# A change to a kernel

A Trainium2 kernel in Tile. Each change is traced through the code before it is run; then its result is given, and at the end why.

## The inputs

From the reference program:

~~~python
D_MODEL = 1024
BATCH = 1
SEQ = 256
DEPTH = 2
GRID_W = 64
CTX_LEN = 256
EPS = 1e-6
N_HEADS = 8
N_KV_HEADS = 2
HEAD_DIM = 64
GQA_GROUP = N_HEADS // N_KV_HEADS
WINDOW = 128
BLOCK = 128
ROPE_BASE = 10000.0
Q_DIM = N_HEADS * HEAD_DIM
KV_DIM = N_KV_HEADS * HEAD_DIM
FNET_GROUPS = 4
FNET_GROUP_DIM = 128
FNET_WIDTH = FNET_GROUPS * FNET_GROUP_DIM
CONV_DIM = 512
CONV_K = 3
N_BRANCH = 3
Q_OFF = 0
K_OFF = Q_OFF + Q_DIM
V_OFF = K_OFF + KV_DIM
F_OFF = V_OFF + KV_DIM
CX_OFF = F_OFF + FNET_WIDTH
CB_OFF = CX_OFF + CONV_DIM
CC_OFF = CB_OFF + CONV_DIM
GATE_OFF = CC_OFF + CONV_DIM
IN_DIM = GATE_OFF + N_BRANCH * D_MODEL
D_FF = 2816
N_EXPERTS = 8
TOP_K = 2
D_EXPERT = 3584
N_DENSE = (DEPTH + 1) // 2
N_MOE = DEPTH // 2
kernel_name = "hybrid_gated_parallel_dit_block"
_drawn_inputs = setup_inputs
def setup_inputs(seed: int = 0) -> dict:
    key = jax.random.key(seed)
    ks = jax.random.split(key, 32)
    D = D_MODEL
    nrm = lambda k, shape, s: jax.random.normal(k, shape, jnp.float32) * s
    gain = lambda k: 1.0 + nrm(k, (DEPTH, D), 0.05)
    return {
        "x": nrm(ks[0], (BATCH, SEQ, D), 1.0),
        "c": nrm(ks[1], (BATCH, D), 1.0),
        "ctx": nrm(ks[2], (BATCH, CTX_LEN, D), 1.0),
        "c_ctx": nrm(ks[3], (D,), 1.0),
        "w_mod": nrm(ks[4], (DEPTH, D, 6 * D), 0.5 * D ** -0.5),
        "b_mod": nrm(ks[5], (DEPTH, 6 * D), 0.02),
        "g_pre_mix": gain(ks[6]),
        "g_post_mix": gain(ks[7]),
        "g_pre_ffn": gain(ks[8]),
        "g_post_ffn": gain(ks[9]),
        "w_in": nrm(ks[10], (DEPTH, D, IN_DIM), D ** -0.5),
        "attn_sink": nrm(ks[11], (DEPTH, N_HEADS), 0.5),
        "w_conv": nrm(ks[12], (DEPTH, CONV_K, CONV_DIM), CONV_K ** -0.5),
        "w_attn_o": nrm(ks[13], (DEPTH, Q_DIM, D), Q_DIM ** -0.5),
        "w_fnet": nrm(ks[14], (DEPTH, FNET_WIDTH, D), FNET_WIDTH ** -0.5),
        "w_conv_out": nrm(ks[15], (DEPTH, CONV_DIM, D), CONV_DIM ** -0.5),
        "w_o": nrm(ks[16], (DEPTH, D, D), D ** -0.5),
        "w_ff_gate": nrm(ks[17], (N_DENSE, D, D_FF), D ** -0.5),
        "w_ff_up": nrm(ks[18], (N_DENSE, D, D_FF), D ** -0.5),
        "w_ff_down": nrm(ks[19], (N_DENSE, D_FF, D), D_FF ** -0.5),
        "w_router": nrm(ks[20], (N_MOE, D, N_EXPERTS), D ** -0.5),
        "b_router": nrm(ks[21], (N_MOE, N_EXPERTS), 0.01),
        "w_exp_gate": nrm(ks[22], (N_MOE, N_EXPERTS, D, D_EXPERT), D ** -0.5),
        "w_exp_up": nrm(ks[23], (N_MOE, N_EXPERTS, D, D_EXPERT), D ** -0.5),
        "w_exp_down": nrm(ks[24], (N_MOE, N_EXPERTS, D_EXPERT, D), D_EXPERT ** -0.5),
    }
def setup_inputs(seed=0):
    import zlib
    import numpy as np
    out = dict(_drawn_inputs(seed))
    spreads = {}
    factors = {'attn_sink': 26.134, 'b_router': 4.465}
    for name, (base, spread) in spreads.items():
        noise = np.random.default_rng([zlib.crc32(name.encode()), seed]).standard_normal(out[name].shape)
        drawn = base * np.exp(spread * noise) if base else spread * noise
        out[name] = __import__('jax').numpy.asarray(drawn.astype(out[name].dtype))
    for name, factor in factors.items():
        out[name] = (out[name] * factor).astype(out[name].dtype)
    return out
~~~

## The kernel

This version passes the check below. Parts that the changes do not touch are left out, as marked.

~~~python
from contextlib import ExitStack
from collections import deque
import concourse.bass as bass
import concourse.tile as tile
from concourse import mybir
from concourse._compat import with_exitstack
F32 = mybir.dt.float32
F32R = mybir.dt.float32r
BF16 = mybir.dt.bfloat16
I32 = mybir.dt.int32
AF = mybir.ActivationFunctionType
OP = mybir.AluOpType
AX = mybir.AxisListType
D = 1024
KD = 8
EPS = 1e-6
NE = 8
# ... lines 18 to 21 left out
CAP = 128
Z_Q, Z_K, Z_V, Z_F, Z_CX, Z_CB, Z_CC, Z_G = 0, 4, 5, 6, 10, 14, 18, 22
FF_PARTS = (8, 8, 6)
SM = {}
_off = 0
for _n, _w in (("cc", 16), ("bmod", 96), ("g", 64), ("wconv", 24), ("sink", 16), ("brt", 8), ("wr", 64), ("erev", 8)):
    SM[_n] = (_off, _off + _w)
    _off += _w
# ... lines 30 to 96 stand in the diff
    PSUM = bass.MemoryType.PSUM
    def pool(name, bufs=1, side=None, space=None):
        kw = {"side": side} if side else {}
        if space is not None:
            kw["space"] = space
        return tc.tile_pool(name=name, bufs=bufs, **kw)
    cst = ctx.enter_context(pool("cst"))
    dense = ExitStack()
    hp = dense.enter_context(pool("hp"))
    mp = dense.enter_context(pool("mp"))
    ps_a = ctx.enter_context(pool("ps_a", 4, space=PSUM))
    ps_d = ctx.enter_context(pool("ps_d", 2, space=PSUM))
    ps_t = ctx.enter_context(pool("ps_t", 2, space=PSUM))
    ctx.enter_context(tc.manual_schedule())
    def bank(kind="a"):
        p = {"a": ps_a, "d": ps_d, "t": ps_t}[kind]
        return p.tile([128, 512], F32, name="bk" + kind, tag="bk" + kind)
    sm = cst.tile([128, SM_W], F32)
    nc.sync.dma_start(out=sm, in_=a["small"])
    ident = cst.tile([128, 128], F32)
    nc.sync.dma_start(out=ident, in_=a["ident"])
    x0s = ctx.enter_context(ExitStack())
# ... lines 119 to 127 left out
    sil = cst.tile([128, KD, 2], F32)
    nc.scalar.activation(out=sil, in_=smv("cc", "p (k s) -> p k s", s=2), func=AF.Silu)
    silr = mp.tile([128, 2, D], F32, name="silr")
    for s, nm in enumerate(("c", "cctx")):
        src = a[nm]
        nc.gpsimd.dma_start(out=silr[:, s], in_=bass.AP(tensor=src.tensor, offset=src.offset, ap=[[0, 128], [1, D]]))
    nc.scalar.activation(out=silr, in_=silr, func=AF.Silu)
    junk = mp.tile([128, D], F32, name="junk")
    modc = [cst.tile([128, 6, 2, KD], F32, name=f"modc{l}") for l in range(2)]
    Scol = {}
    Hcol = {}
    GG = {}
    for l, w in ((0, 1), (0, 2), (1, 1), (1, 2)):
        Scol[l, w] = modc[l][:, 1 if w == 1 else 4]
        Hcol[l, w] = modc[l][:, 0 if w == 1 else 3]
    late = [None]
    def mod_finish(l, v, ns, ks, src=None):
        d = modc[l][:, v, :ns, ks]
        n = ks.stop - ks.start
        nc.vector.tensor_add(d, d if src is None else src, bmod[:, l, v, None, ks].to_broadcast([128, ns, n]))
        gi = {1: 0, 2: 1, 4: 2, 5: 3}.get(v)
        if gi is not None:
            g = gcol[:, gi, l, None, ks].to_broadcast([128, ns, n])
            if v in (1, 4):
                nc.vector.scalar_tensor_tensor(d, d, 1.0, g, op0=OP.add, op1=OP.mult)
            else:
                nc.vector.tensor_mul(d, d, g)
    def mod_unit(l, v, m, ns, form):
        def go(t):
            for s in range(ns):
                nc.vector.scalar_tensor_tensor(junk, t, 1.0, silr[:, s], op0=OP.mult, op1=OP.mult,
                                               accum_out=modc[l][:, v, s, m:m + 1])
            if m == 7:
                mod_finish(l, v, ns, slice(0, 8))
                if form != "col":
                    mod_rows(l, v, ns, form)
        return go
    def mod_rows(l, v, ns, name):
        GG[l, v] = (mp if l == 0 else late[0]).tile([128, ns, D], F32, name=name, tag=name)
        def diag(s, c):
# ... lines 168 to 171 left out
            def mm():
                p = bank("t")
                nc.tensor.matmul(p, lhsT=ones, rhs=dg.rearrange("p j c -> p (j c)"), start=True, stop=True)
                evac(GG[l, v][:, s, c * 512:c * 512 + 512], p)
            defer(1, mm)
        for i, (s, c) in enumerate([(s, c) for s in range(ns) for c in range(2)]):
            defer(1 + 2 * i, lambda s=s, c=c: diag(s, c))
    pend = []
    def defer(n, fn):
        pend.append([n, fn])
    def tick():
        due = []
        for e in pend:
            e[0] -= 1
            if e[0] <= 0:
                due.append(e)
        for e in due:
            pend.remove(e)
            e[1]()
    def flush():
        while pend:
            tick()
    flip = [0]
    def evac(o, i):
        flip[0] ^= 1
        if flip[0]:
            nc.scalar.copy(o, i)
        else:
            nc.vector.tensor_copy(o, i)
# ... lines 201 to 251 stand in the diff
        nc.tensor.matmul(p, lhsT=ll, rhs=rh, start=False, stop=last)
    def fm_tile(p, w, nk, XH, XL, tok, c0=0, width=128):
        wh, wl = (u[:, :nk * width].rearrange("p (k c) -> p k c", c=width) for u in w)
        for k in range(nk):
# ... lines 256 to 297 stand in the diff
            u.append(a["wao"][l, mpair])
            u.append(a["wfn"][l, mpair])
            u.append(a["wco"][l, mpair])
            for m in (2 * mpair, 2 * mpair + 1):
                for b in range(3):
                    u.append(a["win"][l, Z_G + b * 8 + m])
        return u
    weave(layer_units(0), mods(0, [(2, 2, "gg"), (3, 2, "col"), (4, 2, "col")]))
    for i in range(8):
        ws.add(a["wo"][0, i])
    ff_units = []
    m0 = 0
    for n in FF_PARTS:
        for m in range(m0, m0 + n):
            ff_units += [a["wfg"][m], a["wfu"][m]]
        for m in range(m0, m0 + n):
            ff_units.append(a["wfd"][m])
        m0 += n
    weave(ff_units, mods(0, [(5, 2, "gg")]) + mods(1, [(0, 2, "col"), (1, 2, "col")]))
    weave(layer_units(1), mods(1, [(2, 1, "gg1"), (3, 1, "gg3"), (4, 1, "gg4"), (5, 1, "gg2")]))
# ... lines 318 to 357 stand in the diff
        nonlocal hH, hL
        last = l == 1
        nt = ntok // 128
        order = z_order(l)
        bes = ExitStack()
        bp = bes.enter_context(pool(f"br{l}"))
        at = bp.tile([128, 4, ntok], F32, name="at")
        co = bp.tile([128, 4, ntok], F32, name="co")
        ses = ExitStack()
        sp = ses.enter_context(pool(f"at{l}"))
        qH = sp.tile([128, 4, ntok], F32R, name="qH")
        qL = sp.tile([128, 4, ntok], F32R, name="qL")
# ... lines 370 to 377 left out
        def rope(dst):
            p = bank("t")
            nc.tensor.matmul(p[:, :256], lhsT=rot, rhs=dst, start=True, stop=True)
            t1 = sp.tile([128, 256], F32, name="rt", tag="rt", bufs=2)
            nc.vector.tensor_mul(t1, p[:, :256], cs[:, 1])
# ... lines 383 to 391 stand in the diff
            yv = y.rearrange("p (s n) -> p s n", n=256)
            nc.vector.scalar_tensor_tensor(yv[:, :, 1:], uv[:, :, :255], wconv[:, l, c, 0:1], yv[:, :, 1:],
# ... lines 394 to 400 stand in the diff
                z = sp.tile([128, 512], F32, name="zt", tag="zt", bufs=2)
                nc.scalar.activation(out=z[:, :n], in_=p[:, :n], func=AF.Copy, scale=0.125 if i < Z_K else 1.0)
                def rest():
                    if i == Z_V:
                        p = bank("t")
                        for t in range(4):
                            nc.tensor.transpose(p[:, t * 128:(t + 1) * 128], z[:, t * 128:(t + 1) * 128], ident)
                        evac(vT, p.rearrange("p (t c) -> p t c", c=128))
# ... lines 409 to 412 left out
                    else:
                        split_act(qH[:, i], qL[:, i], z[:, :ntok])
                defer(1, rest)
            elif i < Z_CX:
                evac(fz[0][:, i - Z_F], p[:, :ntok])
            elif i < Z_CB:
                cx = sp.tile([128, ntok], F32, name="cx", tag="cx", bufs=2)
# ... lines 420 to 429 stand in the diff
            fm_tile(p[:, :n], ws.next(), KD, hH, hL, slice(0, n))
            z_done(i, p)
            tick()
        fz = [None]
        if last:
# ... lines 435 to 445 stand in the diff
        else:
            for i in order[:6]:
                z_tile(i, "a")
        def attention():
            batches = [(0, 0), (0, 1)] + ([] if last else [(1, 0), (1, 1)])
            P = {}
            def geom(b):
                s, qt = b
                k0, nk = (0, 4) if s == 0 else (2, 2)
                return s, qt, k0, nk, slice(s * 256 + qt * 128, s * 256 + qt * 128 + 128)
            def scores(b, kv):
                s, qt, k0, nk, tk = geom(b)
                rows = slice(kv * 64, kv * 64 + 64)
                keys = slice(k0 * 128, (k0 + nk) * 128)
                mx = sp.tile([128, 4], F32, name="mx", tag="mx", bufs=2)
                sl = []
                for j in range(4):
                    p = bank("a")
                    sc = p[:, :nk * 128]
# ... lines 465 to 469 left out
                    sl.append(sc)
                return sl, mx
            def soft(b, kv, st):
                s, qt, k0, nk, tk = geom(b)
                sl, mx = st
                sk = sink[:, l, kv * 4:kv * 4 + 4]
                nm = sp.tile([128, 4], F32, name="nm", tag="nm", bufs=2)
                den = sp.tile([128, 4], F32, name="den", tag="den", bufs=2)
                es_ = sp.tile([128, 4], F32, name="es", tag="es", bufs=2)
                nc.vector.tensor_tensor(mx, mx, sk, op=OP.max)
                nc.vector.tensor_scalar(nm, mx, -1.0, None, op0=OP.mult)
                nc.vector.tensor_add(es_, sk, nm)
                p = sp.tile([128, 4, 512], F32, name="P", tag="P", bufs=2)
                P[b, kv] = p
                for j in range(4):
                    nc.scalar.activation(out=p[:, j, :nk * 128], in_=sl[j], func=AF.Exp, bias=nm[:, j:j + 1],
                                         accum_out=den[:, j:j + 1])
                nc.scalar.activation(out=es_, in_=es_, func=AF.Exp)
# ... lines 488 to 494 stand in the diff
                def tr(kt):
                    for kv in range(2):
                        p = bank("t")
                        for j in range(4):
                            nc.tensor.transpose(p[:, j * 128:(j + 1) * 128], P[b, kv][:, j, kt * 128:(kt + 1) * 128],
                                                ident)
                        t = sp.tile([128, 512], F32, name="PT", tag="PT", bufs=4)
                        evac(t, p)
                        PT[kt, kv] = t
                def mm(kt):
                    for kv in range(2):
                        r = slice(kv * 64, kv * 64 + 64)
                        nc.tensor.matmul(o[r, :], lhsT=vT[:, k0 + kt, r], rhs=PT[kt, kv],
                                         start=(kt == 0), stop=(kt == nk - 1))
                tr(0)
                for kt in range(nk):
                    if kt + 1 < nk:
                        tr(kt + 1)
                    mm(kt)
                nc.scalar.copy(at[:, :, tk], o.rearrange("p (j t) -> p j t", t=128))
            st = scores(batches[0], 0)
            soft(batches[0], 0, st)
            yield
            for n, b in enumerate(batches):
                st = scores(b, 1)
                soft(b, 1, st)
                yield
                st = None
                if n + 1 < len(batches):
                    st = scores(batches[n + 1], 0)
# ... lines 525 to 539 left out
        for _ in att:
# ... lines 541 to 543 left out
        es = ExitStack()
# ... lines 545 to 585 left out
        mes = ExitStack()
        mgp = mes.enter_context(pool(f"mg{l}"))
        mgH = mgp.tile([128, KD, ntok], F32R, name="mgH")
        mgL = mgp.tile([128, KD, ntok], F32R, name="mgL")
        allt = slice(0, ntok)
        with pool(f"gs{l}") as sp:
            for mpair in range(4):
                wb = [ws.next() for _ in range(3)]
                for mm in range(2):
                    m = 2 * mpair + mm
                    acc = sp.tile([128, ntok], F32, name="acc", tag="acc")
                    for b, (bH, bL) in enumerate(((atH, atL), (fnH, fnL), (coH, coL))):
                        pg = bank("a")[:, :ntok]
                        fm_tile(pg, ws.next(), KD, hH, hL, allt)
                        sg = sp.tile([128, ntok], F32, name="sg", tag="sg", bufs=2)
                        nc.scalar.activation(out=sg, in_=pg, func=AF.Sigmoid)
                        py = bank("d")[:, :ntok]
                        fm_tile(py, wb[b], 4, bH, bL, allt, c0=mm * 128, width=256)
# ... lines 604 to 607 left out
                            nc.vector.tensor_add(acc, acc, sg)
                    split_act(mgH[:, m], mgL[:, m], acc)
                    tick()
        flush()
        es.close()
# ... lines 613 to 623 stand in the diff
        def wo_mm(p, w, u, t):
            wh, wl = (v.rearrange("p (k c) -> p k c", c=512) for v in w)
            tok = slice(t * 128, t * 128 + 128)
            for k2 in range(2):
                k = u * 2 + k2
# ... lines 629 to 669 stand in the diff
        gg = GG[0, 5] if (0, 5) in GG else None
        with pool("ffn") as fp:
            f = fp.tile([128, 4, D], F32, name="f")
            hes = ExitStack()
            fp = hes.enter_context(pool("hid"))
            m0 = 0
            for part, n in enumerate(FF_PARTS):
                hdH = fp.tile([128, 8, 512], F32R, name="hdH", tag="hdH")
                hdL = fp.tile([128, 8, 512], F32R, name="hdL", tag="hdL")
                def hidden(i, pg, pu):
                    sg = fp.tile([128, 512], F32, name="fsg", tag="fsg", bufs=2)
                    nc.scalar.activation(out=sg, in_=pg, func=AF.Silu)
                    nc.vector.tensor_mul(sg, sg, pu)
# ... lines 683 to 698 stand in the diff
                    fm_tile(pu, ws.next(), KD, hH, hL, slice(0, 512))
                    hidden(i, pg, pu)
                    tick()
                    i += 1
                def down(p, w, i, t, c):
                    tok = slice(t * 128, t * 128 + 128)
                    sl = slice(c * 512, c * 512 + 512)
                    wh, wl = w
                    nc.tensor.matmul(p, lhsT=hdH[:, i, tok], rhs=wh[:, sl], start=(i == 0), stop=False)
                    nc.tensor.matmul(p, lhsT=hdL[:, i, tok], rhs=wh[:, sl], start=False, stop=False)
                    nc.tensor.matmul(p, lhsT=hdH[:, i, tok], rhs=wl[:, sl], start=False, stop=(i == n - 1))
                if part < 2:
                    pf = [[bank("a"), None] for _ in range(4)]
                    for t, kd in enumerate("ddtt"):
                        pf[t][1] = bank(kd)
                    for i in range(n):
                        w = ws.next()
# ... lines 716 to 718 left out
                    for t in range(4):
                        for c in range(2):
                            d = f[:, t, c * 512:c * 512 + 512]
                            if part == 0:
                                evac(d, pf[t][c])
# ... lines 724 to 726 left out
            flush()
            hH = hp.tile([128, KD, 512], F32R, name="hH", tag="hH")
            hL = hp.tile([128, KD, 512], F32R, name="hL", tag="hL")
            gg = GG[0, 5]
# ... lines 731 to 739 stand in the diff
                for i in range(n):
                    if t == 0:
# ... lines 742 to 760 stand in the diff
            tail.append(rest)
    mixing(0, 512)
    dense_ffn()
    mixing(1, 256)
    xr = xres[0]
    dense.close()
# ... lines 767 to 773 stand in the diff
    nc.vector.memset(onesb, 1.0)
    trib = cst.tile([128, 128], BF16)
    nc.vector.memset(trib, 1.0)
    nc.gpsimd.affine_select(out=trib, in_=trib, pattern=[[1, 128]], compare_op=OP.is_gt, fill=0.0, base=0,
# ... lines 778 to 780 left out
    f = mo.tile([128, 2, D], F32, name="fm")
    lg = mo.tile([128, 2, NE], F32, name="lg")
    gate = mo.tile([128, 2, NE], F32, name="gate")
    mask = mo.tile([128, 2, NE], F32, name="mask")
    maskh = mo.tile([128, 2, NE], BF16, name="maskh")
    rank = mo.tile([128, 2, NE], F32, name="rank")
    nc.vector.memset(f, 0.0)
# ... lines 788 to 794 stand in the diff
            hf = sp.tile([128, KD, 128], F32, name="hf", tag="hf")
            for c in range(2):
                p = bank("t")
                for j in range(4):
                    k = c * 4 + j
                    nc.tensor.transpose(p[:, j * 128:(j + 1) * 128], xn[:, k * 128:(k + 1) * 128], ident)
                evac(hf[:, 4 * c:4 * c + 4], p.rearrange("p (k c) -> p k c", c=128))
            p = bank("d")
            for k in range(KD):
                nc.tensor.matmul(p[:, :NE], lhsT=hf[:, k], rhs=wr[:, k], start=(k == 0), stop=(k == KD - 1))
            nc.vector.tensor_add(lg[:, t], p[:, :NE], smv("brt"))
        def small(n, w=NE, dt=F32):
            return sp.tile([128, 2, w], dt, name=n)
        erev = smv("erev")[:, None, :].to_broadcast([128, 2, NE])
        oh = []
        mv = []
        for r in range(2):
# ... lines 812 to 814 left out
            nc.vector.tensor_tensor(e, lg, m.to_broadcast([128, 2, NE]), op=OP.is_equal)
# ... lines 816 to 818 left out
            nc.vector.tensor_tensor(e, e, b.to_broadcast([128, 2, NE]), op=OP.is_equal)
            mv.append(m)
# ... lines 821 to 880 left out
    def experts(stream, which, base):
# ... lines 882 to 893 left out
        todo = []
# ... lines 895 to 912 left out
        def gemm_up(p, xH, xL):
            for h in range(2):
                wh, wl = (v.rearrange("p (k c) -> p k c", c=512) for v in stream.next())
# ... lines 916 to 930 left out
        def downs(pv):
# ... lines 932 to 936 left out
            for h in range(2):
                wh, wl = (v.rearrange("p (k c) -> p k c", c=D) for v in stream.next())
                for k2 in range(2):
                    kk = 2 * h + k2
                    for c in range(2):
                        sl = slice(c * 512, c * 512 + 512)
                        fst, lst = j == 0 and kk == 0, j == NJ - 1 and kk == 3
                        nc.tensor.matmul(py[c], lhsT=hH_[:, kk], rhs=wh[:, k2, sl], start=fst, stop=False)
                        nc.tensor.matmul(py[c], lhsT=hL_[:, kk], rhs=wh[:, k2, sl], start=False, stop=False)
                        nc.tensor.matmul(py[c], lhsT=hH_[:, kk], rhs=wl[:, k2, sl], start=False, stop=lst)
            if j == NJ - 1:
                combine(e, down.pop(e), pv["pr"])
        nxt = None
        for n, e in enumerate(which):
            for j in range(NJ):
                pg = bank("a")
                gemm_up(pg, pr[0], pr[1])
                if prev is not None:
                    transposes(prev)
                pu = bank("a")
                gemm_up(pu, pr[0], pr[1])
                sg = mo.tile([128, 512], F32, name="esg", tag="esg", bufs=2)
                nc.scalar.activation(out=sg, in_=pg, func=AF.Silu)
                hid = mo.tile([128, 512], F32, name="ehid", tag="ehid", bufs=2)
                nc.vector.tensor_mul(hid, sg, pu)
                if prev is not None:
                    downs(prev)
                prev = {"e": e, "j": j, "hid": hid, "pr": pr}
                if j == 4 and n + 1 < len(which):
                    nxt = prep(which[n + 1], base)
                tick()
            pr = nxt
# ... lines 969 to 984 stand in the diff
    f = {k: np.asarray(v) for k, v in inputs.items()}
    r = {}
    c = np.ascontiguousarray
    def cols(w, width, kn):
        K, N = w.shape[-2:]
        lead = w.shape[:-2]
        w = w.reshape(*lead, kn, 128, N // width, width)
        n = len(lead)
        w = w.transpose(*range(n), n + 2, n + 1, n, n + 3)
        return c(w.reshape(*lead, N // width, 128, kn * width))
    perm = np.concatenate([np.concatenate([np.arange(j * 64, j * 64 + 64), np.arange((4 + j) * 64, (4 + j) * 64 + 64)])
                           for j in range(4)])
# ... lines 997 to 1003 stand in the diff
    r["wao"] = cols(f["w_attn_o"][:, perm, :], 256, 4)
    r["wfn"] = cols(f["w_fnet"], 256, 4)
    r["wco"] = cols(f["w_conv_out"], 256, 4)
    wo = f["w_o"].reshape(2, 4, 2, 128, 2, 512).transpose(0, 4, 1, 3, 2, 5)
    r["wo"] = c(wo.reshape(2, 8, 128, 1024))
    r["wfg"] = cols(f["w_ff_gate"][0], 128, 8)
    r["wfu"] = cols(f["w_ff_up"][0], 128, 8)
    r["wfd"] = c(f["w_ff_down"][0].reshape(NFF, 128, 1024))
    for n, k in (("weg", "w_exp_gate"), ("weu", "w_exp_up")):
        w = f[k][0].reshape(NE, 2, 4, 128, NJ, 512).transpose(0, 4, 1, 3, 2, 5)
        r[n] = c(w.reshape(NE, NJ, 2, 128, 2048))
    wed = f["w_exp_down"][0].reshape(NE, NJ, 2, 2, 128, 1024).transpose(0, 1, 2, 4, 3, 5)
    r["wed"] = c(wed.reshape(NE, NJ, 2, 128, 2048))
# ... lines 1017 to 1019 left out
    def put(n, v):
        sm[:, SM[n][0]:SM[n][1]] = v.reshape(128, -1)
    cc = np.stack([f["c"][0], f["c_ctx"]], axis=-1)
    put("cc", cc.reshape(8, 128, 2).transpose(1, 0, 2))
    put("bmod", f["b_mod"].reshape(2, 6, 8, 128).transpose(3, 0, 1, 2))
    g = np.stack([f["g_pre_mix"], f["g_post_mix"], f["g_pre_ffn"], f["g_post_ffn"]])
    put("g", g.reshape(4, 2, 8, 128).transpose(3, 0, 1, 2))
    put("wconv", f["w_conv"].reshape(2, 3, 4, 128).transpose(3, 0, 2, 1))
    put("sink", np.broadcast_to(f["attn_sink"].reshape(1, 16), (128, 16)))
    put("brt", np.broadcast_to(f["b_router"].reshape(1, 8), (128, 8)))
# ... lines 1030 to 1072 left out
~~~

## The check

Each version is built for the chip and then run in the instruction-level simulator with its race detector on. The run must end, and the outputs must be finite and agree with the reference within bounds. A version can fail by a data race, a semaphore race, a deadlock, NaN or inf, wrong values, a read of memory that it has not written, or a refusal by the build. The simulator fills memory that was never written with NaN and refuses most reads of bytes that still belong to an earlier tile. Tile gives a tile its slot at its first write; tiles of one tag take their slots in the order in which the code first writes them, while other ready work may be reordered; a deadlock over slots is found when the kernel is built.

## Change 1, to the kernel above

~~~diff
--- before.py
+++ after.py
@@ -30,67 +30,64 @@
 SM_W = _off
 AHEAD = 3
 class Stream:
-    def __init__(self, nc, raw_pool, hl_pool, shape, nraw, ahead):
+    def __init__(self, nc, raws, hl_pool, shape, ahead):
         self.nc = nc
-        self.raw_pool, self.hl_pool = raw_pool, hl_pool
+        self.raws = raws
+        self.hl_pool = hl_pool
         self.shape = shape
-        self.nraw, self.ahead = nraw, ahead
+        self.ahead = ahead
         self.items = []
         self.raw = {}
         self.hl = deque()
         self.i_dma = 0
         self.i_do = 0
-    def add(self, ap):
-        self.items.append((ap, None))
-    def add_raw(self, ap, fn):
+        self.spare = []
+    def add(self, ap, fn=None):
         self.items.append((ap, fn))
-    def add_call(self, fn):
-        self.items.append((None, fn))
     def loads(self):
-        live = len(self.raw)
-        while self.i_dma < len(self.items) and live < self.nraw:
-            ap = self.items[self.i_dma][0]
-            if ap is not None:
-                t = self.raw_pool.tile(self.shape, F32, name="raw", tag="raw")
-                self.nc.sync.dma_start(out=t, in_=ap)
-                self.raw[self.i_dma] = t
-                live += 1
+        while self.i_dma < len(self.items) and len(self.raw) < len(self.raws):
+            pool = self.raws[self.i_dma % len(self.raws)]
+            t = pool.tile(self.shape, F32, name="raw", tag="raw")
+            self.nc.sync.dma_start(out=t, in_=self.items[self.i_dma][0])
+            self.raw[self.i_dma] = t
             self.i_dma += 1
     def split(self, t):
-        h = self.hl_pool.tile(self.shape, F32R, name="wh", tag="wh")
-        l = self.hl_pool.tile(self.shape, F32R, name="wl", tag="wl")
+        pool = self.spare.pop(0) if self.spare else self.hl_pool
+        h = pool.tile(self.shape, F32R, name="wh", tag="wh")
+        l = pool.tile(self.shape, F32R, name="wl", tag="wl")
         self.nc.scalar.copy(h, t)
         self.nc.vector.tensor_sub(l, t, h)
         return h, l
+    def one(self):
+        fn = self.items[self.i_do][1]
+        t = self.raw.pop(self.i_do)
+        self.i_do += 1
+        if fn is None:
+            self.hl.append(self.split(t))
+        else:
+            fn(t)
+        self.loads()
+        return fn is None
     def pump(self, n=None):
         n = self.ahead if n is None else n
         self.loads()
         while len(self.hl) < n and self.i_do < len(self.items):
-            ap, fn = self.items[self.i_do]
-            i = self.i_do
-            self.i_do += 1
-            if ap is None:
-                fn()
-                continue
-            t = self.raw.pop(i)
-            if fn is None:
-                self.hl.append(self.split(t))
-            else:
-                fn(t)
-            self.loads()
-    def step(self, n):
-        for _ in range(n):
-            ap, fn = self.items[self.i_do]
-            t = self.raw.pop(self.i_do)
-            self.i_do += 1
-            fn(t)
-            self.loads()
+            self.one()
     def next(self):
         if not self.hl:
             self.pump(1)
         u = self.hl.popleft()
         self.pump()
         return u
+def together(*gens):
+    gens = list(gens)
+    while gens:
+        for g in list(gens):
+            if next(g, None) is None:
+                gens.remove(g)
+def run(gen):
+    for _ in gen:
+        pass
 @with_exitstack
 def hybrid_kernel(ctx: ExitStack, tc: tile.TileContext, a: dict, out: bass.AP):
     nc = tc.nc
@@ -201,51 +198,74 @@
     def split_act(hd, ld, src):
         nc.scalar.copy(hd, src)
         nc.vector.tensor_sub(ld, src, hd)
-    def rinv_of(sp, ss, n):
-        r = sp.tile([128, n], F32, name="rinv", tag="rinv", bufs=4)
+    def rinv_of(sp, ss):
+        r = sp.tile([128, 1], F32, name="rinv", tag="rinv", bufs=4)
         nc.vector.tensor_scalar(r, ss, 1.0 / D, EPS, op0=OP.mult, op1=OP.add)
         nc.scalar.activation(out=r, in_=r, func=AF.Sqrt)
         nc.vector.reciprocal(r, r)
         return r
-    def pre_norm(sp, xt):
+    def pre_norm(sp, xt, keep=None):
         xn = sp.tile([128, D], F32, name="xn", tag="xn", bufs=2)
         ss = sp.tile([128, 1], F32, name="ss", tag="ss", bufs=4)
         nc.scalar.activation(out=xn, in_=xt, func=AF.Square, accum_out=ss)
-        r = rinv_of(sp, ss, 1)
+        yield 1
+        r = rinv_of(sp, ss)
+        yield 1
         nc.scalar.activation(out=xn, in_=xt, func=AF.Copy, scale=r[:, 0:1])
-        return xn
+        if keep is not None:
+            keep.append(xn)
+        yield 1
     def to_fm(sp, xn, t, S, Hc, hH, hL):
         s = t // 2
         y = sp.tile([128, KD, 128], F32, name="yfm", tag="yfm")
+        ps = []
         for c in range(2):
             p = bank("t")
             for j in range(4):
                 k = c * 4 + j
                 nc.tensor.transpose(p[:, j * 128:(j + 1) * 128], xn[:, k * 128:(k + 1) * 128], ident)
-            for j in range(4):
+            ps.append(p)
+        yield 1
+        for j in range(4):
+            for c in range(2):
                 k = c * 4 + j
-                pj = p[:, j * 128:(j + 1) * 128]
+                pj = ps[c][:, j * 128:(j + 1) * 128]
                 if c == 0:
                     nc.vector.tensor_scalar(y[:, k], pj, S[:, s, k:k + 1], Hc[:, s, k:k + 1], op0=OP.mult, op1=OP.add)
                 else:
                     nc.scalar.activation(out=y[:, k], in_=pj, func=AF.Identity, scale=S[:, s, k:k + 1],
                                          bias=Hc[:, s, k:k + 1])
+            if j == 1:
+                yield 1
+        yield 1
         tok = slice(t * 128, t * 128 + 128)
         nc.scalar.copy(hH[:, :, tok], y)
+        yield 1
         nc.vector.tensor_sub(hL[:, :, tok], y, hH[:, :, tok])
+        yield 1
     def post_norm(sp, p0, p1, xt, gg):
         jk = sp.tile([128, 512], BF16, name="jk", tag="jk")
         ss = sp.tile([128, 2], F32, name="ss2", tag="ss2", bufs=4)
         nc.scalar.activation(out=jk, in_=p0, func=AF.Square, accum_out=ss[:, 0:1])
         nc.scalar.activation(out=jk, in_=p1, func=AF.Square, accum_out=ss[:, 1:2])
+        yield 1
         s1 = sp.tile([128, 1], F32, name="ss", tag="ss", bufs=4)
         nc.vector.tensor_add(s1, ss[:, 0:1], ss[:, 1:2])
-        r = rinv_of(sp, s1, 1)
+        r = rinv_of(sp, s1)
+        yield 1
         for c, p in enumerate((p0, p1)):
             sl = slice(c * 512, c * 512 + 512)
             u = sp.tile([128, 512], F32, name="upd", tag="upd")
             nc.vector.scalar_tensor_tensor(u, p, r[:, 0:1], gg[:, sl], op0=OP.mult, op1=OP.mult)
             nc.vector.tensor_add(xt[:, sl], xt[:, sl], u)
+            yield 1
+    def both_norms(sp, p0, p1, xt, gg, keep):
+        yield from post_norm(sp, p0, p1, xt, gg)
+        yield from pre_norm(sp, xt, keep)
+    dummy = cst.tile([128, 1], F32)
+    nc.vector.memset(dummy, 1.0)
+    def table(func):
+        nc.scalar.activation(out=dummy, in_=dummy, func=func)
     def mm3(p, lh, ll, rh, rl, first, last):
         nc.tensor.matmul(p, lhsT=lh, rhs=rh, start=first, stop=False)
         nc.tensor.matmul(p, lhsT=lh, rhs=rl, start=False, stop=False)
@@ -256,42 +276,24 @@
             mm3(p, wh[:, k, c0:c0 + 128], wl[:, k, c0:c0 + 128], XH[:, k, tok], XL[:, k, tok], k == 0, k == nk - 1)
     rawp = dense.enter_context(pool("rawp", 3))
     hlp = dense.enter_context(pool("hlp", 6))
-    ws = Stream(nc, rawp, hlp, [128, 1024], 3, AHEAD)
-    p_first = bank("d")
-    def first_cols(k, v):
-        def go(t):
-            tv = t.rearrange("p (k c) -> p k c", c=128)
-            c = (v * KD + k) * 2
-            for kk in range(KD):
-                nc.tensor.matmul(p_first[:, c:c + 2], lhsT=tv[:, kk], rhs=sil[:, kk, :],
-                                 start=(kk == 0), stop=(kk == KD - 1))
-            mod_finish(0, v, 2, slice(k, k + 1), src=p_first[:, c:c + 2, None])
-        return go
-    for k in range(KD):
-        for v in range(2):
-            ws.add_raw(a["wmodk"][v * KD + k], first_cols(k, v))
+    ws = Stream(nc, [rawp] * 3, hlp, [128, 1024], AHEAD)
     def z_order(l):
         o = [Z_K, Z_V] + [Z_Q + j for j in range(4)]
         for c in range(4):
             o += [Z_CX + c, Z_CC + c, Z_CB + c]
         return o + [Z_F + g for g in range(4)]
     def mods(l, todo):
-        return [("raw", a["wmodc"][l, v * 8 + m], mod_unit(l, v, m, ns, form)) for v, ns, form in todo for m in range(8)]
-    def put(e):
-        if e[0] == "raw":
-            ws.add_raw(e[1], e[2])
-        else:
-            ws.add_call(e[1])
+        return [(a["wmodc"][l, v * 8 + m], mod_unit(l, v, m, ns, form)) for v, ns, form in todo for m in range(8)]
     def weave(units, extra):
         n, m = len(units), len(extra)
         d = 0
         for i, u in enumerate(units):
             while d < m and d * n <= i * m:
-                put(extra[d])
+                ws.add(*extra[d])
                 d += 1
             ws.add(u)
         for e in extra[d:]:
-            put(e)
+            ws.add(*e)
     def layer_units(l):
         u = [a["win"][l, i] for i in z_order(l)]
         for mpair in range(4):
@@ -318,40 +320,77 @@
     for i in range(8):
         ws.add(a["wo"][1, i])
     xs = [None] * 4
-    def load_x(xp0, xp1):
+    hH = hp.tile([128, KD, 512], F32R, name="hH", tag="hH")
+    hL = hp.tile([128, KD, 512], F32R, name="hL", tag="hL")
+    def load_x(xp0, xp1, q=None):
         x = [p.tile([128, D], F32, name=f"x{t}") for t, p in enumerate((xp0, xp0, xp1, xp1))]
         for t in range(4):
             src = a["x"] if t < 2 else a["ctx"]
-            nc.sync.dma_start(out=x[t], in_=src[(t % 2) * 128:(t % 2) * 128 + 128, :])
-        return x
-    hH = hp.tile([128, KD, 512], F32R, name="hH", tag="hH")
-    hL = hp.tile([128, KD, 512], F32R, name="hL", tag="hL")
+            (q or nc.sync).dma_start(out=x[t], in_=src[(t % 2) * 128:(t % 2) * 128 + 128, :])
+            yield x
     with ExitStack() as es:
         xp = es.enter_context(pool("x0", side="right"))
-        x = load_x(xp, xp)
         sp = es.enter_context(pool("n0", side="right"))
-        ws.loads()
+        w0p = es.enter_context(pool("w0", 8, side="right"))
+        units = [(k, v) for k in range(KD) for v in range(2)]
+        w0 = []
+        def load_w0(n):
+            for _ in range(n):
+                i = len(w0)
+                if i == len(units):
+                    return
+                k, v = units[i]
+                t = w0p.tile([128, 1024], F32, name="w0", tag="w0")
+                nc.sync.dma_start(out=t, in_=a["wmodk"][k] if v == 0 else a["wmodc"][0, KD + k])
+                w0.append(t)
+        lx = load_x(xp, xp)
+        for t in range(4):
+            x = next(lx)
+            load_w0(2)
+        p_first = bank("d")
         xT = sp.tile([128, KD, 512], F32, name="xT")
-        for t in range(4):
-            xn = pre_norm(sp, x[t])
-            for c in range(2):
-                p = bank("t")
-                for j in range(4):
-                    k = c * 4 + j
-                    nc.tensor.transpose(p[:, j * 128:(j + 1) * 128], xn[:, k * 128:(k + 1) * 128], ident)
-                evac(xT[:, 4 * c:4 * c + 4, t * 128:(t + 1) * 128], p.rearrange("p (k c) -> p k c", c=128))
-        for k in range(KD):
-            ws.step(2)
+        n_done = 0
+        def column(k):
+            t, u = w0[2 * k], w0[2 * k + 1]
+            tv = t.rearrange("p (k c) -> p k c", c=128)
+            for kk in range(KD):
+                nc.tensor.matmul(p_first[:, 2 * k:2 * k + 2], lhsT=tv[:, kk], rhs=sil[:, kk, :],
+                                 start=(kk == 0), stop=(kk == KD - 1))
+            for s in range(2):
+                nc.vector.scalar_tensor_tensor(junk, u, 1.0, silr[:, s], op0=OP.mult, op1=OP.mult,
+                                               accum_out=modc[0][:, 1, s, k:k + 1])
+            mod_finish(0, 0, 2, slice(k, k + 1), src=p_first[:, 2 * k:2 * k + 2, None])
+            mod_finish(0, 1, 2, slice(k, k + 1))
+        def affine(k):
             for s in range(2):
                 xv = xT[:, k, s * 256:(s + 1) * 256]
                 nc.vector.tensor_scalar(xv, xv, Scol[0, 1][:, s, k:k + 1], Hcol[0, 1][:, s, k:k + 1],
                                         op0=OP.mult, op1=OP.add)
             split_act(hH[:, k], hL[:, k], xT[:, k])
+        for t in range(4):
+            keep = []
+            run(pre_norm(sp, x[t], keep))
+            column(t)
+            load_w0(2)
+            for c in range(2):
+                p = bank("t")
+                for j in range(4):
+                    k = c * 4 + j
+                    nc.tensor.transpose(p[:, j * 128:(j + 1) * 128], keep[0][:, k * 128:(k + 1) * 128], ident)
+                nc.scalar.copy(xT[:, 4 * c:4 * c + 4, t * 128:(t + 1) * 128], p.rearrange("p (k c) -> p k c", c=128))
+        ws.loads()
+        for k in range(KD):
+            if k + 4 < KD:
+                column(k + 4)
+            affine(k)
+            if k == 4:
+                ws.pump(1)
         ws.pump()
     tail = []
-    def run_tail():
-        while tail:
-            tail.pop(0)()
+    def run_tail(n=1):
+        for _ in range(n):
+            if tail:
+                tail.pop(0)()
     xres = [None]
     xps = ExitStack()
     def mixing(l, ntok):
@@ -383,9 +422,9 @@
             nc.vector.tensor_mul(dst, dst, cs[:, 0])
             nc.vector.tensor_add(dst, dst, t1)
         cur = {}
-        def conv(c):
+        def conv(c, p):
             u = cur["cx"]
-            nc.vector.tensor_mul(u, cur["cc"], u)
+            nc.vector.tensor_mul(u, p, u)
             y = co[:, c]
             nc.vector.tensor_scalar(y, u, wconv[:, l, c, 1:2], None, op0=OP.mult)
             uv = u.rearrange("p (s n) -> p s n", n=256)
@@ -394,7 +433,6 @@
                                            op0=OP.mult, op1=OP.add)
             nc.vector.scalar_tensor_tensor(yv[:, :, :255], uv[:, :, 1:], wconv[:, l, c, 2:3], yv[:, :, :255],
                                            op0=OP.mult, op1=OP.add)
-            nc.vector.tensor_mul(y, y, cur["cb"])
         def z_done(i, p):
             if i <= Z_V:
                 n = ntok if i < Z_K else 512
@@ -420,10 +458,9 @@
                 nc.scalar.copy(cx, p[:, :ntok])
                 cur["cx"] = cx
             elif i >= Z_CC:
-                cur["cc"] = p[:, :ntok]
+                conv(i - Z_CC, p[:, :ntok])
             else:
-                cur["cb"] = p[:, :ntok]
-                conv(i - Z_CB)
+                nc.vector.tensor_mul(co[:, i - Z_CB], co[:, i - Z_CB], p[:, :ntok])
         def z_tile(i, kind):
             p = bank(kind)
             n = 512 if i in (Z_K, Z_V) else ntok
@@ -435,11 +472,12 @@
             st = [(i, bank("a"), ws.next()) for i in order[:2]]
             for i, p, w in st:
                 fm_tile(p[:, :256], w, KD, hH, hL, slice(0, 256))
-            for i in order[2:4]:
+            ws.ahead = AHEAD
+            for n, i in enumerate(order[2:6]):
                 z_tile(i, "d")
+                if n == 0:
+                    run_tail()
             run_tail()
-            for i in order[4:6]:
-                z_tile(i, "d")
             for i, p, w in st:
                 fm_tile(p[:, 256:], w, KD, hH, hL, slice(256, 512))
                 z_done(i, p)
@@ -488,7 +526,8 @@
                 nc.vector.tensor_add(den, den, es_)
                 nc.vector.reciprocal(den, den)
                 for j in range(4):
-                    nc.vector.tensor_scalar(p[:, j, :nk * 128], p[:, j, :nk * 128], den[:, j:j + 1], None, op0=OP.mult)
+                    nc.scalar.activation(out=p[:, j, :nk * 128], in_=p[:, j, :nk * 128], func=AF.Copy,
+                                         scale=den[:, j:j + 1])
             def pv(b, o):
                 s, qt, k0, nk, tk = geom(b)
                 PT = {}
@@ -613,11 +652,14 @@
         if l == 0:
             xp0 = ctx.enter_context(pool("xr0", side="right"))
             xp1 = xps.enter_context(pool("xr1", side="right"))
-            xres[0] = load_x(xp0, xp1)
+            for x in load_x(xp0, xp1, nc.scalar):
+                xres[0] = x
         xr = xres[0]
         gg = GG[l, 2]
         wes = ExitStack()
         sp = wes.enter_context(pool(f"wn{l}", side="right"))
+        xes = ExitStack()
+        ws.spare = [xes.enter_context(pool(f"wx{l}", 2, side="right"))] * 2
         if l == 0:
             hH = hp.tile([128, KD, 512], F32R, name="hH", tag="hH")
             hL = hp.tile([128, KD, 512], F32R, name="hL", tag="hL")
@@ -629,41 +671,41 @@
                 nc.tensor.matmul(p, lhsT=mgH[:, k, tok], rhs=wh[:, k2], start=(k == 0), stop=False)
                 nc.tensor.matmul(p, lhsT=mgL[:, k, tok], rhs=wh[:, k2], start=False, stop=False)
                 nc.tensor.matmul(p, lhsT=mgH[:, k, tok], rhs=wl[:, k2], start=False, stop=(k == 7))
-        pc0 = [bank("a") for _ in range(nt)]
-        for u in range(4):
-            w = ws.next()
-            for t in range(nt):
-                wo_mm(pc0[t], w, u, t)
         wc = []
-        pc1 = {}
-        xns = {}
+        xns = []
+        ws.ahead = 0
+        table(AF.Sqrt)
         def fin(t):
-            post_norm(sp, pc0[t], pc1[t], xr[t], gg[:, t // 2])
-            if l == 0:
-                xns[t] = pre_norm(sp, xr[t])
+            return both_norms(sp, pc[t][0], pc[t][1], xr[t], gg[:, t // 2], xns)
         def fm(t):
-            to_fm(sp, xns.pop(t), t, Scol[0, 2], Hcol[0, 2], hH, hL)
-        ws.ahead = 1
+            return to_fm(sp, xns[t], t, Scol[0, 2], Hcol[0, 2], hH, hL)
+        pc = {}
         for t in range(nt):
-            pc1[t] = bank("d")
-            for u in range(4):
+            pc[t] = [bank("da"[t % 2]) for _ in range(2)]
+            for u in range(8):
                 if t == 0:
                     wc.append(ws.next())
-                wo_mm(pc1[t], wc[u], u, t)
-            if t == nt - 1:
-                ws.ahead = AHEAD
-            if l == 0 and t >= 2:
-                fm(t - 2)
-            fin(t)
+                wo_mm(pc[t][u // 4], wc[u], u % 4, t)
+                if t == 1 and u == 0:
+                    run(fin(0))
+                if t >= 2 and u == 1:
+                    together(fin(t - 1), fm(t - 2))
+                if t == nt - 1 and u == 4:
+                    ws.ahead = 2
+                    ws.pump()
         if l == 0:
+            tail.append(lambda: together(fin(3), fm(2)))
             def rest():
-                for t in (2, 3):
-                    fm(t)
+                run(fm(3))
                 wes.close()
             tail.append(rest)
+            xes.close()
+            mes.close()
         else:
+            run(post_norm(sp, pc[1][0], pc[1][1], xr[1], gg[:, 0]))
+            xes.close()
             wes.close()
-        mes.close()
+            mes.close()
     def dense_ffn():
         nonlocal hH, hL
         xr = xres[0]
@@ -683,16 +725,24 @@
                     split_act(hdH[:, i], hdL[:, i], sg)
                 i = 0
                 if part == 0:
-                    ws.ahead = 2
-                    st = [(bank("a"), ws.next()) for _ in range(4)]
-                    for tok in (slice(0, 256), slice(256, 512)):
-                        for p, w in st:
-                            fm_tile(p[:, tok], w, KD, hH, hL, tok)
-                        run_tail()
-                    ws.ahead = AHEAD
-                    hidden(0, st[0][0], st[1][0])
-                    hidden(1, st[2][0], st[3][0])
-                    i = 2
+                    ws.ahead = 1
+                    st = []
+                    for u in range(6):
+                        if u >= 4:
+                            ws.ahead = 0
+                        st.append((bank("da"[u < 4]), ws.next()))
+                        fm_tile(st[u][0][:, :256], st[u][1], KD, hH, hL, slice(0, 256))
+                        if u == 1:
+                            run_tail()
+                    run_tail()
+                    table(AF.Silu)
+                    for u, (p, w) in enumerate(st):
+                        fm_tile(p[:, 256:], w, KD, hH, hL, slice(256, 512))
+                        if u % 2:
+                            hidden(u // 2, st[u - 1][0], p)
+                            ws.ahead = min(u // 2 + 1, AHEAD)
+                            ws.pump()
+                    i = 3
                 while i < n:
                     pg, pu = bank("a"), bank("a")
                     fm_tile(pg, ws.next(), KD, hH, hL, slice(0, 512))
@@ -731,9 +781,12 @@
             nes = ExitStack()
             sp = nes.enter_context(pool("fnrm", side="right"))
             wd = []
-            xns = {}
+            xns = []
+            table(AF.Sqrt)
+            def fin(t):
+                return both_norms(sp, f[:, t, :512], f[:, t, 512:], xr[t], gg[:, t // 2], xns)
             def fm(t):
-                to_fm(sp, xns.pop(t), t, Scol[1, 1], Hcol[1, 1], hH, hL)
+                return to_fm(sp, xns[t], t, Scol[1, 1], Hcol[1, 1], hH, hL)
             ws.ahead = 0
             for t in range(4):
                 pt = [bank("d" if t == 2 else "a") for _ in range(2)]
@@ -742,19 +795,20 @@
                         wd.append(ws.next())
                     for c in range(2):
                         down(pt[c], wd[i], i, t, c)
+                    if t >= 2 and i == 1:
+                        together(fin(t - 1), fm(t - 2))
                 if t == 3:
-                    ws.ahead = AHEAD
+                    ws.ahead = 2
+                    ws.pump()
                 for c in range(2):
                     d = f[:, t, c * 512:c * 512 + 512]
                     nc.vector.tensor_add(d, pt[c], d)
-                if t >= 2:
-                    fm(t - 2)
-                post_norm(sp, f[:, t, :512], f[:, t, 512:], xr[t], gg[:, t // 2])
-                xns[t] = pre_norm(sp, xr[t])
+                if t == 0:
+                    run(fin(0))
             hes.close()
+            tail.append(lambda: together(fin(3), fm(2)))
             def rest():
-                for t in (2, 3):
-                    fm(t)
+                run(fm(3))
                 nes.close()
                 xps.close()
                 late[0] = ctx.enter_context(pool("late", side="right"))
@@ -767,7 +821,6 @@
     mo = ctx.enter_context(pool("mo"))
     rp = ctx.enter_context(pool("mraw", 5))
     mh = ctx.enter_context(pool("mhl", 3))
-    es2 = Stream(nc, rp, mh, [128, 2048], 5, 2)
     iota = cst.tile([128, CAP], F32)
     nc.gpsimd.iota(iota, pattern=[[1, CAP]], base=0, channel_multiplier=0, allow_small_or_imprecise_dtypes=True)
     onesb = cst.tile([128, 128], BF16)
@@ -788,7 +841,9 @@
     wr = smv("wr", "p (k e) -> p k e", e=NE)
     with pool("rt") as sp:
         for t in range(2):
-            xn = pre_norm(sp, xr[t])
+            keep = []
+            run(pre_norm(sp, xr[t], keep))
+            xn = keep[0]
             nc.vector.tensor_mul(xn, xn, GG[1, 4][:, 0])
             nc.vector.tensor_add(xn, xn, GG[1, 3][:, 0])
             split_act(h2H[:, t], h2L[:, t], xn)
@@ -969,16 +1024,16 @@
         transposes(prev)
         downs(prev)
         flush()
-    experts(es2, list(range(NE)), 0)
+    experts(Stream(nc, [rp] * 5, mh, [128, 2048], 2), list(range(NE)), 0)
     top = nc.values_load(cnt[0:1, NE:NE + 1], min_val=0, max_val=256)
     with tc.If(top > CAP):
         for e in range(NE):
             n_e = nc.values_load(cnt[0:1, e:e + 1], min_val=0, max_val=256)
             with tc.If(n_e > CAP):
-                experts(Stream(nc, rp, mh, [128, 2048], 5, 2), [e], CAP)
+                experts(Stream(nc, [rp] * 5, mh, [128, 2048], 2), [e], CAP)
     with pool("fin") as sp:
         for t in range(2):
-            post_norm(sp, f[:, t, :512], f[:, t, 512:], xr[t], GG[1, 5][:, 0])
+            run(post_norm(sp, f[:, t, :512], f[:, t, 512:], xr[t], GG[1, 5][:, 0]))
             nc.sync.dma_start(out=out[t * 128:(t + 1) * 128, :], in_=xr[t])
 def _layout(inputs):
     import numpy as np
@@ -997,7 +1052,7 @@
     win = f["w_in"]
     win = np.concatenate([win[:, :, perm], win[:, :, 512:]], axis=2)
     r["win"] = cols(win, 128, 8)
-    r["wmodk"] = cols(f["w_mod"][0, :, :2048], 128, 8)
+    r["wmodk"] = cols(f["w_mod"][0, :, :1024], 128, 8)
     r["wmodc"] = c(f["w_mod"].transpose(0, 2, 1).reshape(2, 48, 128, 1024))
     r["c"] = c(f["c"][0])
     r["cctx"] = c(f["c_ctx"])
~~~

### Trace

1. Inventory, in diff order.
- Stream: raw pools become a list, `add` takes `fn`, and `spare` pools are added for tags `wh`/`wl`.
- Norms become generators, and `table` writes `dummy`.
- The first modulation moves to pool `w0` (8 slots).
- `run_tail` pops one entry. `conv` now runs at the CC tile.
- The softmax scale moves to the scalar engine.
- The `wo` phase holds eight weights and banks `pc[t]`, with pool `wx`.
- FFN part 0 starts with six units.
- FFN part 2 defers `fin(3)` to the tail.
- The MoE part gets adapted calls, and `wmodk` has 1024 columns.

2. Stream. `loads` is bounded by `len(self.raw) < len(self.raws)`, which is 3 of 3 slots. No item has a None address any more, since `add_call` is gone. A raw tile is popped, read by `fn` or `split`, and only then does `self.loads()` write the next one.

3. First modulation. `load_w0(2)` runs four times, giving 8 tiles in 8 slots. In trip t=0 `column(0)` reads `w0[0]` and `w0[1]`, then tiles 8 and 9 reuse those slots. At t=3 tiles 14 and 15 reuse the slots of 6 and 7, already read by `column(3)`. Later, k=0 runs `column(4)` on tiles 8 and 9, and k=3 runs `column(7)` on 14 and 15. `affine(k)` follows columns 0..k+4, so Scol and Hcol are written first. The source `wmodc[0, KD + k]` is v=1, row block k, the layout `mod_unit` uses. `wmodk` is now indexed only by k in 0..7, matching 1024/128 = 8. `mod_finish(0, 0, ...)` has `gi` None, so only the bias is added, and v=1 gets (d+1)*g.

4. Generators. Each one yields 1, so `next(g, None) is None` is true only at exhaustion. `keep.append(xn)` precedes the last yield. `fm(t)` evaluates `xns[t]` when called: with `together(fin(1), fm(0))`, entry 0 came from `run(fin(0))`. Tag `xn` has 2 slots: `fin(2)` takes the slot of xns[0], read by `fm(0)` one trip earlier, and `fin(3)` takes that of xns[1], read by `fm(1)` in trip 3.

5. Convolution. Per c the order is CX, CC, CB. `conv(i - Z_CC, p)` writes `co[:, c]`, and CB then multiplies it by its bank. Each vector instruction has only one PSUM tensor input. The product is unchanged.

6. `wo` weights. Entering, `hl` holds 3 splits from `hlp`, and `ws.ahead = 0`. u=0..2 use those. u=3 and 4 take the two `spare` entries, in a pool with two slots per tag. u=5..7 take the other three `hlp` slots, for 6 of 6. In layer 0, at t=nt-1, u=4 the call `ws.pump()` writes two more, over weights 0 and 1, whose last matmuls were already issued. No cycle here.

7. `wo` banks. t=0 uses two "d", t=1 two "a", t=2 two "d", t=3 two "a". `run(fin(0))` at t=1, u=0 comes before t=2 writes "d". In the FFN, st 0 and 1 take the "a" slots of pc[1], read by `fin(1)` at t=2. st 2 and 3 need those of pc[3], and `run_tail()` at u==1 issues `fin(3)` just before. st 4 and 5 are "d", from pc[2], read at t=3. These PSUM pools, `xr` and `wn0` all stay open until the tail has run, so deferring `fin(3)` is sound here.

8. FFN start slots. With ahead 1, units 0..4 are split by u=3. Ahead is 0 from u=4, so unit 5 is the sixth. The next pump comes after u=1 finishes its second half, over unit 0. `fm(0)` and `fm(1)` precede the first half, and both tail entries precede the second half. That closes.

9. FFN part 2. Does everything read by its deferred `fin(3)` outlive the function? It reads `f[:, t, :512], f[:, t, 512:]`. But `f = fp.tile([128, 4, D], F32, name="f")` is in `with pool("ffn") as fp:`, and `tail.append(lambda: together(fin(3), fm(2)))` is inside that block. The `with` ends when `dense_ffn()` returns, with the lambda uncalled. Previously `post_norm` for t=3 ran inside the block, and only `fm` was deferred, with operands in `fnrm` and `hp`. The `fnrm` pool remains open until `rest`, but nothing keeps `ffn` open.

10. What takes f's bytes? `mixing(1, 256)` opens `br1` and `at1` on the same side. `at` and `co` are 4*256*4 = 4096 bytes each, and `qH` and `qL` also 4096 each. Stacked from where the 16384-byte `f` started, `qH` lies at offset 8192, inside `f`. The left stack below (`cst`, `hp`, `mp`, `rawp`, `hlp`) is unchanged.

11. Order in `mixing(1)`. st 0 and 1 run their first halves. Then n=0 calls `z_tile(order[2], "d")`, a Q tile. `z_done` writes `zt` with `nc.scalar.activation`, and the `tick()` in `z_tile` runs the deferred `split_act(qH..., qL...)`, a scalar copy into `qH`. Only afterwards does `run_tail()` issue `fin(3)`, whose first instruction is a scalar `AF.Square` reading `f[:, 3, :512]`.

12. Consequence. The release of `f` depends on all its accessors, including this late Square. The copy into `qH` needs that release. The Square stands behind that copy on the scalar engine, whose queue is strict FIFO by the Trainium skill's PSUM page, and `tc.manual_schedule()` keeps the written order. So the copy waits for the release, the release for the Square, and the Square for the copy: a cycle. Had the release instead been fixed at pool exit, the Square would read bytes now held by `qH` or its neighbours; that is the alternative form.

13. Remaining places. The softmax scale is a scalar Copy on SBUF with a `[128,1]` scale, which is legal. `Z_V` and late rows: `mod_rows` for l=1 is reached at extra 7, placed before unit 13, while both tail calls finish with at most 9 units split, so `late[0]` would be set. Layer 1's `wo` closes `xes` before `wes`, in stack order. The MoE call sites run their generators fully.

14. Weighing. The single fault found is `fin(3)` of the FFN reading `f` after its pool ended, and it is certain on the written order. The forecast is a slot cycle found at build, with an illegal read of reused bytes as the second possibility.

Verdict before the run: it deadlocks (chance of passing: 5 in 100).

### Result

The version deadlocked.

~~~text
DeadlockException: Deadlock detected!
Tile raw_6437 (needed by I-6438, InstDMACopy from kernel.py::51) is waiting for a slot of tag 'raw' (without tag= or offset=, a tile's tag is its name) of pool 'rawp' (bufs=3); all of that tag's slots are held by raw_6342, raw_6348, raw_6354.
If the tiles on a line above must be live at the same time, raise bufs= for their tag or give some of them another tag.
  line 1124, in kernel: with tile.TileContext(nc) as tc:
~~~

## Trying a fix

Steps 9 to 12 found it. Slot raw_6342 stays held because the vector modulation read preceding raw_6437 queues behind the blocked tail work; I-6438 is therefore a symptom. `fin(3)` must finish with `f` before pool `ffn` closes.

~~~diff
--- before.py
+++ after.py
@@ -806,6 +806,7 @@
                 if t == 0:
                     run(fin(0))
+            run(fin(3))
             hes.close()
-            tail.append(lambda: together(fin(3), fm(2)))
+            tail.append(lambda: run(fm(2)))
             def rest():
                 run(fm(3))
~~~

All reads of `f` now precede the first writes of layer 1, so its release needs nothing queued behind `qH`. The tail keeps two entries, both reading only `fnrm`, PSUM and constants. Tag `xn` still fits two slots: `fm(1)` precedes `fin(3)`, and entries 2 and 3 remain for the tail. No space is added. The main risk is a fault in layer 1 or the expert part that the build never reached. Chance of passing: 82 in 100.

The patched version passed the check.

The pass confirms that moving `fin(3)` ahead of `hes.close()` suffices; it does not show which reader held the raw tiles, and the patched version was not run on a chip. The patch cures the fault and gives up only the deferral of `fin(3)` and its interleaving with `fm(2)`. "both reading only `fnrm`, PSUM and constants" is false: `to_fm` also reads `hH`, from `hp`, in its `tensor_sub`. "first writes of layer 1" holds for `br1` and `at1`; `ws.pump()` already splits layer 1 weights earlier.

## Why change 1 failed

A tile's release waits for all its accessors, which is Tile's rule, so an accessor may not be queued behind a write that needs the released bytes. The in-order scalar queue is stated on the Trainium skill's PSUM page, and `tc.manual_schedule()` is in the code. Before the change, `post_norm` for t=3 ran before the pool closed; only `fm` was deferred, and it does not read `f`.

On a chip. The build stops while the instructions are being ordered, so no program exists and nothing reaches a chip.

The trace in hindsight. Steps 9, 11 and 12 decided it, and they hold. The byte sizes, the six of six `hlp` slots, and extra 7 before unit 13 (7*58 = 406, 13*32 = 416) hold on recount. Step 10 assumed the placement order inside the pools, with some `at1` tiles left out. Step 12 left open a read of reused bytes; the result settles that the build stops first. The trace did not predict the tag that the message names, and step 2's bound of three raw tiles stands, because that tag is only where the stall surfaced. The patched version passed with the rest of the change in place, which agrees with step 7's finding that the deferred `fin(3)` of the `wo` phase is sound.

To carry over. When a change defers work into a closure, list every tile the closure reads or writes and check that each one's pool is still open where the closure is called; also check which writes to any tile of a later pool on the reused bytes are queued ahead of the closure's instructions, on the same engine or on one that they wait for.
